# A change to a kernel

A Trainium2 kernel in raw Bass. Each change is traced through the code before it is run; then its result is given, and at the end why.

## The inputs

From the reference program:

~~~python
D_MODEL = 1024
BATCH = 1
SEQ = 512
DEPTH = 2
DEC_BATCH = 8
DEC_SEQ = 8
PAST_LEN = 1024
PAGE_SIZE = 128
HEAD_DIM = 64
POOL_WINDOWS = (2, 4, 8, 16)
POOL_GROUP = D_MODEL // 16
POOL_WIDTH = POOL_GROUP * len(POOL_WINDOWS)
POOL_BUF = max(POOL_WINDOWS) - 1
ATT_WIDTH = 3 * D_MODEL // 8
ATT_HEADS = ATT_WIDTH // HEAD_DIM
DILATED_GROUPS = ((128, 1), (512, 4), (2048, 16))
ATT_BUF = max(w for w, _ in DILATED_GROUPS)
ROPE_DIM = HEAD_DIM // 4
ROPE_THETA = 500000.0
NEG_INF = -1e30
RWKV_WIDTH = 3 * D_MODEL // 8
RWKV_HEADS = RWKV_WIDTH // HEAD_DIM
DECAY_LORA = 64
ICLR_LORA = 64
GATE_LORA = 128
RWKV_PROJ = 3 * RWKV_WIDTH + DECAY_LORA + ICLR_LORA + GATE_LORA
GN_EPS = HEAD_DIM * 1e-5
MIX_WIDTH = POOL_WIDTH + ATT_WIDTH + RWKV_WIDTH
IN_WIDTH = POOL_WIDTH + 3 * ATT_WIDTH + RWKV_PROJ
N_KEYS = 128
N_EXPERTS = N_KEYS * N_KEYS
PEER_HEADS = 8
PEER_TOPK = 16
PEER_QDIM = 256
PEER_BLOCK = 128
RMS_EPS = 1e-6
~~~

The reference program's inputs, by name, type and shape:

~~~text
x_prompt: float32 [1, 512, 1024]
x_sample: float32 [8, 8, 1024]
state_pool: float32 [2, 8, 15, 256]
cache_k: float32 [2, 8, 1024, 6, 64]
cache_v: float32 [2, 8, 1024, 6, 64]
state_shift: float32 [2, 8, 1408]
state_wkv: float32 [2, 8, 6, 64, 64]
norm1_g: float32 [2, 1024]
norm2_g: float32 [2, 1024]
final_g: float32 [1024]
w_in: float32 [2, 1024, 2816]
w_out: float32 [2, 1024, 1024]
pool_w: float32 [2, 4, 64, 64]
pool_scale: float32 [2, 256]
rwkv_mu: float32 [2, 1408]
rwkv_w0: float32 [2, 384]
rwkv_w_up: float32 [2, 64, 384]
rwkv_a0: float32 [2, 384]
rwkv_a_up: float32 [2, 64, 384]
rwkv_g_up: float32 [2, 128, 384]
rwkv_k_k: float32 [2, 384]
rwkv_k_a: float32 [2, 384]
rwkv_r_k: float32 [2, 6, 64]
rwkv_ln_w: float32 [2, 384]
rwkv_ln_b: float32 [2, 384]
peer_wq: float32 [2, 1024, 2048]
peer_subkeys: float32 [2, 8, 2, 128, 128]
peer_u: float32 [2, 16384, 1024]
peer_v: float32 [2, 16384, 1024]
~~~

## The kernel

This version passes the check below. Parts that the changes do not touch are left out, as marked.

~~~python
from contextlib import ExitStack, contextmanager
from collections import namedtuple
import numpy as np
import concourse.bass as bass
from concourse import mybir
F32 = mybir.dt.float32
F32R = mybir.dt.float32r
U32 = mybir.dt.uint32
BF16 = mybir.dt.bfloat16
ALU = mybir.AluOpType
ACT = mybir.ActivationFunctionType
X = mybir.AxisListType.X
P = 128
LAYERS = 2
D = 1024
KD = D // P
TP_, TS_ = 512, 64
T = TP_ + TS_
HALF = T // 2
NT = 5
# ... lines 21 to 37 left out
PH, TOPK = 8, 16
# ... lines 39 to 42 left out
TPAD = NT * P
EG = 2
# ... lines 45 to 53 left out
class Parts:
    pass
def sbuf(nc, name, shape, dt):
    return nc.sbuf_tensor(f"{name}_{next(_serial)}", shape, dt)
# ... lines 58 to 74 left out
            def _(sp):
                for sem in sems:
                    sp.sem_clear(sem)
def load_constants(nc, c):
    with stage(nc, "loaded") as (block, s):
        @block.sync
        def _(sp):
# ... lines 82 to 88 stand in the diff
        std = ctx.enter_context(sbuf(nc, "norm_std", [P, NT], F32))
        inv = ctx.enter_context(sbuf(nc, "norm_inv", [P, NT], F32))
        xn = ctx.enter_context(sbuf(nc, "norm_xn", [P, NT, D], F32))
# ... lines 92 to 98 stand in the diff
                    ins = nc.scalar.activation(junk[0:r, :], m.h[0:r, i, :], ACT.Square,
                                               accum_out=ssq[0:r, i:i + 1])
                    ins.then_inc(s.squares, 1)
# ... lines 102 to 104 left out
                    nc.scalar.activation(std[0:r, i:i + 1], ssq[0:r, i:i + 1], ACT.Sqrt).then_inc(s.rooted, 1)
                for n in range(2 * NT):
                    i, r, k = n // 2, ROWS[n // 2], 4 * (n % 2)
# ... lines 108 to 113 stand in the diff
                for i, r in enumerate(ROWS):
                    dve.wait_ge(s.squares, i + 1)
                    nc.vector.tensor_scalar(ssq[0:r, i:i + 1], ssq[0:r, i:i + 1], 1.0 / D, RMS_EPS,
# ... lines 117 to 122 left out
                def low(n):
                    i, r, k = n // 2, ROWS[n // 2], 4 * (n % 2)
                    dve.wait_ge(s.hi, n + 1)
                    nc.vector.tensor_tensor(m.x_lo[:, k:k + 4, i * P:i * P + r], xg[:, n % 2, :, 0:r],
                                            m.x_hi[:, k:k + 4, i * P:i * P + r].bitcast(F32), ALU.subtract
                                            ).then_inc(s.lo, 1)
                for n in range(2 * NT):
                    i, r, k = n // 2, ROWS[n // 2], 4 * (n % 2)
                    dve.wait_ge(s.turned, n + 1)
                    if n >= 2:
                        dve.wait_ge(s.lo, n - 1)
# ... lines 134 to 140 left out
            def _(pe):
                for n in range(2 * NT):
                    i, r = n // 2, ROWS[n // 2]
                    pe.wait_ge(s.scaled, i + 1)
                    if n >= 4:
                        pe.wait_ge(s.gained, n - 3)
                    for q in range(4):
                        k = 4 * (n % 2) + q
                        ins = nc.tensor.transpose(ps[:, n % 4, q, 0:r], xn[0:r, i, k * P:(k + 1) * P],
                                                  m.ident[0:r, 0:r])
                    ins.then_inc(s.turned, 1)
def three_passes(nc, out, w_hi, w_lo, x_hi, x_lo, first, last):
    nc.tensor.matmul(out, w_lo, x_hi, start=first, stop=False)
    nc.tensor.matmul(out, w_hi, x_lo, start=False, stop=False)
    return nc.tensor.matmul(out, w_hi, x_hi, start=False, stop=last)
def project(nc, m, w, blocks, out):
    odd = blocks % 2
    with ExitStack() as ctx:
        wb = ctx.enter_context(sbuf(nc, "proj_w", [P, 2, KD, P], F32))
        w_hi = ctx.enter_context(sbuf(nc, "proj_w_hi", [P, 2, KD, P], F32R))
        w_lo = ctx.enter_context(sbuf(nc, "proj_w_lo", [P, 2, KD, P], F32R))
        ps = ctx.enter_context(psum(nc, "proj_ps", [P, 4, 512], F32))
        with stage(nc, "even_in", "odd_in", "hi", "lo", "made", "copied_lo", "copied_hi") as (block, s):
            landed = (s.even_in, s.odd_in)
            @block.sync
            def _(sp):
                for j in range(2):
                    sp.dma_start(wb[:, j], w[j]).then_inc(landed[j], 16)
                def refill(i, j):
                    sp.wait_ge(s.lo, i * 2 + (j + 1))
                    sp.dma_start(wb[:, j], w[i * 2 + (2 + j)]).then_inc(landed[j], 16)
                with sp.Fori(0, blocks // 2 - 1) as i:
                    for j in range(2):
                        refill(i, j)
                if odd:
                    refill(blocks // 2 - 1, 0)
            @block.tensor
            def _(pe):
                def body(i, first, js=(0, 1)):
                    for j in js:
                        pe.wait_ge(s.lo, i * 2 + (j + 1))
                        for half in range(2):
# ... lines 183 to 188 left out
                            ins.then_inc(s.made, 1)
# ... lines 190 to 195 left out
            def _(act):
                def split(i, j, first=False):
                    act.wait_ge(landed[j], i * 16 + 16)
                    if not first:
                        act.wait_ge(s.made, i * 4 + (2 * j - 2))
                    nc.scalar.activation(w_hi[:, j], wb[:, j], ACT.Copy).then_inc(s.hi, 1)
                def copy(i, j):
                    act.wait_ge(s.made, i * 4 + (2 * j + 1))
                    nc.scalar.activation(out[:, bass.ds(i * 2 + j, 1), 0:HALF],
                                         ps[:, 2 * j:2 * j + 1, 0:HALF], ACT.Copy).then_inc(s.copied_lo, 1)
# ... lines 206 to 218 left out
            def _(dve):
                def split(i, j):
                    dve.wait_ge(s.hi, i * 2 + (j + 1))
                    nc.vector.tensor_tensor(w_lo[:, j], wb[:, j], w_hi[:, j].bitcast(F32),
                                            ALU.subtract).then_inc(s.lo, 1)
                def copy(i, j):
                    dve.wait_ge(s.made, i * 4 + (2 * j + 2))
                    nc.vector.tensor_copy(out[:, bass.ds(i * 2 + j, 1), HALF:T],
                                          ps[:, 2 * j + 1:2 * j + 2, 0:HALF]).then_inc(s.copied_hi, 1)
# ... lines 228 to 239 left out
def rotate(nc, m):
    with ExitStack() as ctx:
# ... lines 242 to 244 left out
        with stage(nc, "swapped", "mixed", "dve_step", "v_turned", "v_copied") as (block, s):
# ... lines 246 to 276 left out
            def _(act):
                for i, r in enumerate(ROWS):
                    act.wait_ge(s.v_turned, i + 1)
                    nc.scalar.activation(m.v_tok[0:r, i, :], vps[0:r, i % 2, 0:PAIRS * P], ACT.Copy).then_inc(s.v_copied, 1)
class Pooling:
# ... lines 282 to 284 left out
        def sb(name, shape):
            return ctx.enter_context(sbuf(nc, name, shape, F32))
# ... lines 287 to 293 left out
    def load(self, sp, s):
        m = self.m
        sp.dma_start(self.xs[:, :, :, 0:POOL_BUF].rearrange("p a b r -> p (a b) r"),
                     m.dram.state_pool[m.l]).then_inc(s.pool_in, 16)
        sp.dma_start(self.scale[:], m.dram.pool_scale[m.l]).then_inc(s.pool_in, 16)
        sp.dma_start(self.inv[:], m.dram.c_pool_inv).then_inc(s.pool_in, 16)
        sp.wait_ge(s.pool_zeroed, 1)
        for a in range(2):
            for o in range(2):
                sp.dma_start(self.w[64 * o:64 * o + 64, a, 64 * o:64 * o + 64],
                             m.dram.pool_w[m.l, 2 * a + o]).then_inc(s.pool_in, 16)
        sp.dma_start(m.dram.p_pool[m.l], m.proj[:, 0:2, TP_ - POOL_BUF:TP_]).then_inc(s.pool_stored, 16)
# ... lines 306 to 311 left out
    def means(self, pool, s):
# ... lines 313 to 323 left out
        for x, sums, other, wd in ((xp, self.sums_p, self.other_p, self.WP), (xs, self.sums_s, self.other_s, self.WS)):
            for a in range(2):
                for o in range(2):
# ... lines 327 to 330 left out
                    done, src, dst = 2, sums[:, a], other[:]
                    while done < win:
                        lo = 2 * done - 1
# ... lines 334 to 354 left out
def attend_prompt(nc, m):
    units = [(qt, h) for qt in range(4) for h in range(HEADS)]
    with ExitStack() as ctx:
        sm = ctx.enter_context(sbuf(nc, "att_s", [P, 2, TP_], F32))
        pr = ctx.enter_context(sbuf(nc, "att_p", [P, 2, TP_], F32))
# ... lines 360 to 368 left out
            def _(sp):
                sp.dma_start(lc[:], m.dram.count_prompt).then_inc(s.counts_in, 16)
                sp.dma_start(m.dram.out_k[m.l], m.proj[:, BK:BK + PAIRS, :]).then_inc(s.stored, 16)
                sp.dma_start(m.dram.out_v[m.l], m.proj[:, BV:BV + PAIRS, :]).then_inc(s.stored, 16)
                sp.wait_ge(s.stored, 32)
# ... lines 374 to 454 left out
def attend_sample(nc, m):
    R = HEADS * STEPS
    NKEYS = PAST + TS_
    NKB = PAST // P
    H3 = HEADS * HD
    with ExitStack() as ctx:
# ... lines 461 to 466 left out
        pr = ctx.enter_context(sbuf(nc, "dec_p", [R, 2, NKEYS], F32))
# ... lines 468 to 567 left out
            def _(pool):
                pooling.means(pool, s)
# ... lines 570 to 613 left out
def rwkv_prepare(nc, m, r):
    rw = m.proj_rw[:]
    halves = [(c, half, slice(half * HALF, (half + 1) * HALF)) for c in range(PAIRS) for half in range(2)]
    with ExitStack() as ctx:
# ... lines 618 to 629 left out
        with stage(nc, "loaded", "shifted", "stored", "dve_step", "act_step", "gates_in", "w_up", "w_read",
# ... lines 631 to 633 left out
            def _(sp):
                for dst, src in ((shift[:], m.dram.state_shift[m.l]), (mu[:], m.dram.rwkv_mu[m.l]), (vec[:], m.dram.rwkv_vec[m.l]),
                                 (wa_up[:], m.dram.rwkv_wa[m.l]), (g_up[:], m.dram.rwkv_g[m.l])):
                    sp.dma_start(dst, src).then_inc(s.loaded, 16)
                sp.dma_start(r.states[:], m.dram.state_wkv[m.l]).then_inc(s.states_in, 16)
                sp.wait_ge(s.lasts, 2)
                sp.dma_start(m.dram.p_shift[m.l], last_p[:]).then_inc(s.stored, 16)
                sp.dma_start(m.dram.s_shift[m.l], last_s[:]).then_inc(s.stored, 16)
                sp.wait_ge(s.states_in, 16)
                sp.wait_ge(s.stored, 32)
# ... lines 644 to 699 left out
            def _(pool):
                nc.gpsimd.memset(r.state[:], 0.0)
                for c in range(PAIRS):
                    pool.wait_ge(s.lengths, c + 1)
                    nc.gpsimd.tensor_tensor(r.kk[:, c, :], r.kk[:, c, :], sq[:, c, :], ALU.mult).then_inc(s.unit, 1)
            @block.vector
            def _(dve):
                st = Steps(dve, s.dve_step)
                def split(x, lo, hi):
# ... lines 709 to 768 left out
def rwkv_tile(nc, m, r, tile, w, masks, chunks):
# ... lines 770 to 776 left out
    with ExitStack() as ctx:
        def sb(name, shape):
            return ctx.enter_context(sbuf(nc, name, shape, F32))
        kr = sb("rt_kr", [P, PAIRS, 2, w])
        ki, bi = sb("rt_ki", [P, PAIRS, w]), sb("rt_bi", [P, PAIRS, w])
        ke, be, vs = sb("rt_ke", [P, PAIRS, w]), sb("rt_be", [P, PAIRS, w]), sb("rt_vs", [P, PAIRS, w])
# ... lines 783 to 804 left out
        with stage(nc, *names) as (block, s):
# ... lines 806 to 917 left out
            def _(pe):
# ... lines 919 to 991 left out
                else:
# ... lines 993 to 1002 left out
                    for h in range(HEADS):
# ... lines 1004 to 1007 left out
                        pe.wait_ge(s.u_in, h + 1)
# ... lines 1009 to 1022 left out
def rwkv_out(nc, m, r):
    NHT = NT * HEADS
    with ExitStack() as ctx:
# ... lines 1026 to 1030 left out
        with stage(nc, "stored", "centred", "squared", "varied", "rooted", "normed", "back", "scaled",
                   "dve_step") as (block, s):
            @block.sync
            def _(sp):
                sp.dma_start(m.dram.p_wkv[m.l], r.state[:]).then_inc(s.stored, 16)
                sp.dma_start(m.dram.s_wkv[m.l], r.states[:]).then_inc(s.stored, 16)
                sp.wait_ge(s.stored, 32)
# ... lines 1038 to 1056 left out
            def _(act):
                act.wait_ge(s.centred, 1)
                nc.scalar.activation(osq[:], o, ACT.Square).then_inc(s.squared, 1)
                act.wait_ge(s.varied, 1)
                nc.scalar.activation(stat[:, 2, :], stat[:, 1, :], ACT.Sqrt).then_inc(s.rooted, 1)
                for c in range(PAIRS):
                    act.wait_ge(s.back, c + 1)
                    for part, t in ((0, slice(0, TP_)), (1, slice(TP_, T))):
                        ins = nc.scalar.activation(m.mixed[:, 5 + c, t], ps[:, c, part, 0:t.stop - t.start],
                                                   ACT.Identity, bias=r.vec[:, GN_B, c:c + 1], scale=r.vec[:, GN_W, c:c + 1])
                    ins.then_inc(s.scaled, 1)
            @block.tensor
            def _(pe):
                pe.wait_ge(s.normed, 1)
                for c in range(PAIRS):
                    for i, rows in enumerate(ROWS):
                        ins = nc.tensor.transpose(ps[:, c, i // 4, (i % 4) * P:(i % 4) * P + rows],
                                                  r.o[0:rows, i, c * P:(c + 1) * P], m.ident[0:rows, 0:rows])
                    ins.then_inc(s.back, 1)
def rwkv(nc, m):
    with ExitStack() as ctx:
        def sb(name, shape):
            return ctx.enter_context(sbuf(nc, name, shape, F32))
# ... lines 1080 to 1093 left out
def mix_out(nc, m):
    with ExitStack() as ctx:
        w = ctx.enter_context(sbuf(nc, "out_w", [P, KD, D], F32))
        w_hi = ctx.enter_context(sbuf(nc, "out_w_hi", [P, KD, D], F32R))
        w_lo = ctx.enter_context(sbuf(nc, "out_w_lo", [P, KD, D], F32R))
# ... lines 1099 to 1101 left out
        with stage(nc, "loaded0", "loaded1", "hi", "lo", "made", "added") as (block, s):
            loaded = (s.loaded0, s.loaded1)
            @block.sync
            def _(sp):
                for n in range(2):
                    q = slice(4 * n, 4 * n + 4)
                    sp.dma_start(w[:, q], m.dram.w_out[m.l, :, q]).then_inc(loaded[n], 16)
            @block.scalar
            def _(act):
                for k in range(KD):
                    nc.scalar.activation(x_hi[:, k], m.mixed[:, k], ACT.Copy)
                    act.wait_ge(loaded[k // 4], 16)
                    nc.scalar.activation(w_hi[:, k], w[:, k], ACT.Copy).then_inc(s.hi, 1)
            @block.tensor
            def _(pe):
# ... lines 1117 to 1121 left out
                for k in range(KD):
                    pe.wait_ge(s.lo, k + 1)
                    for n in range(8):
                        ins = products(n, k)
                        if k == KD - 1:
                            ins.then_inc(s.made, 1)
                for n in range(8, 2 * NT):
# ... lines 1129 to 1131 left out
                    ins.then_inc(s.made, 1)
            @block.vector
            def _(dve):
                for k in range(KD):
                    dve.wait_ge(s.hi, k + 1)
                    nc.vector.tensor_tensor(x_lo[:, k], m.mixed[:, k], x_hi[:, k].bitcast(F32), ALU.subtract)
                    nc.vector.tensor_tensor(w_lo[:, k], w[:, k], w_hi[:, k].bitcast(F32),
                                            ALU.subtract).then_inc(s.lo, 1)
                for n in range(2 * NT):
                    i, half, rows = n // 2, n % 2, ROWS[n // 2]
                    dve.wait_ge(s.made, n + 1)
                    hh = m.h[0:rows, i, half * 512:(half + 1) * 512]
                    nc.vector.tensor_tensor(hh, hh, ps[0:rows, n % 8, :], ALU.add).then_inc(s.added, 1)
# ... lines 1145 to 1163 left out
    for lo, hi, width in CANDIDATES:
        n = (hi - lo) * width
        ins = nc.vector.tensor_tensor(
            r.cand[:, :, at:at + n].rearrange("p i (a b) -> p i a b", b=width),
            r.top[:, :, 0, lo:hi].unsqueeze(3).to_broadcast([P, NT, hi - lo, width]),
            r.top[:, :, 1, 0:width].unsqueeze(2).to_broadcast([P, NT, hi - lo, width]), ALU.add)
# ... lines 1170 to 1174 left out
def find_slots(nc, L, r, par):
# ... lines 1176 to 1181 left out
    L(nc.vector.tensor_scalar(a, r.shiftedf[:, 0], 1.0, 0.0, ALU.subtract, ALU.max))
# ... lines 1183 to 1189 left out
    L(nc.vector.tensor_tensor(start, start, start2, ALU.min))
    L(nc.vector.tensor_tensor(r.slot[:, 1], pf, start, ALU.subtract))
    for n in range(2):
# ... lines 1193 to 1205 stand in the diff
        r.spare = sb("rt_spare", [P, 2 * NT, NKEY])
        r.top = sb("rt_top", [P, NT, 2, TOPK])
        r.idx = sb("rt_idx", [P, NT, 2, TOPK], U32)
        r.idxf = [sb("rt_idxf", [P, NT, 2, TOPK], BF16) for _ in range(2)]
        r.cand, r.cand2 = sb("rt_cand", [P, NT, NCAND]), sb("rt_cand2", [P, NT, NCAND])
        r.best = sb("rt_best", [P, NT, TOPK])
        r.place = [sb("rt_place", [P, NT, TOPK], U32) for _ in range(2)]
        r.shifted, r.shiftedf = sb("rt_shift", [P, 2, NT * TOPK], U32), sb("rt_shiftf", [P, 2, NT * TOPK])
        r.dec = sb("rt_dec", [P, 4, NT * TOPK])
        r.slot = sb("rt_slot", [P, 2, NT * TOPK], BF16)
        r.slots = sb("rt_slots", [P, TOPK, NT * TOPK], BF16)
        r.eq, r.picked = (sb("rt_" + n, [P, 2, TOPK, NT * TOPK], BF16) for n in ("eq", "picked"))
        r.out = sb("rt_out", [P, 3, NT, PH, TOPK])
        gs = sb("rt_gs", [P, 2, NT * PH])
# ... lines 1220 to 1226 stand in the diff
                def _(sp):
                    if make is not None:
                        sp.dma_start(r.keys[:], m.dram.peer_keys[m.l, make]).then_inc(s.keys_in, 16)
                    if split is not None:
                        sp.dma_start(r.w[:], m.dram.peer_wq[m.l, bass.ds(split * 2, 2)]
                                     .rearrange("b p k c -> p b k c")).then_inc(s.w_in, 16)
                @block.tensor
                def _(pe):
                    if make is None:
                        return
                    w_hi, w_lo = r.w_hi[1 - par], r.w_lo[1 - par]
                    for j in range(2):
                        for half in range(2):
                            t = slice(half * HALF, (half + 1) * HALF)
                            for k in range(KD):
                                ins = three_passes(nc, r.q_ps[:, 2 * j + half, 0:HALF], w_hi[:, j, k, :],
                                                   w_lo[:, j, k, :], m.x_hi[:, k, t], m.x_lo[:, k, t],
                                                   k == 0, k == KD - 1)
# ... lines 1245 to 1250 stand in the diff
                                               start=True, stop=True)
                        if n % 4 == 3 or n == 2 * NT - 1:
                            ins.then_inc(s.scored, 1)
                @block.scalar
                def _(act):
                    if split is not None:
                        act.wait_ge(s.w_in, 16)
                        for j in range(2):
                            nc.scalar.activation(r.w_hi[par][:, j], r.w[:, j], ACT.Copy).then_inc(s.w_hi, 1)
                    if make is not None:
                        for n in range(4):
                            act.wait_ge(s.made, n + 1)
                            nc.scalar.activation(r.q[:, n // 2, (n % 2) * HALF:(n % 2 + 1) * HALF],
                                                 r.q_ps[:, n, 0:HALF], ACT.Copy).then_inc(s.q_in, 1)
                        for n in range(3):
                            c = slice(4 * n, min(4 * n + 4, 2 * NT))
                            act.wait_ge(s.scored, n + 1)
                            nc.scalar.activation(r.sc[1 - par][:, c, :], r.s_ps[:, c, :], ACT.Copy)
                @block.gpsimd
                def _(pool):
                    G = Steps(pool, s.pool_step).link
                    if look is not None:
                        pool.wait_ge(s.hot, 1)
# ... lines 1274 to 1280 left out
                    if split is not None:
                        for j in range(2):
                            pool.wait_ge(s.w_hi, j + 1)
                            nc.gpsimd.tensor_tensor(r.w_lo[par][:, j], r.w[:, j], r.w_hi[par][:, j].bitcast(F32),
                                                    ALU.subtract)
                    if look is not None:
                        for n in (TOPK // 2, TOPK // 4):
                            ins = nc.gpsimd.tensor_tensor(r.picked[:, :, 0:n], r.picked[:, :, 0:n],
                                                          r.picked[:, :, n:2 * n], ALU.add)
                            if n > TOPK // 4:
                                G(ins)
                        ins.then_inc(s.picked, 1)
                @block.vector
                def _(dve):
                    L = Steps(dve, s.dve_step).link
                    if look is not None:
# ... lines 1297 to 1306 stand in the diff
                            nc.vector.tensor_reduce(r.out[:, a, :, bass.ds(look, 1), :],
# ... lines 1308 to 1314 stand in the diff
            turn(i * 2 + 1, 1, make=i * 2 + 2, split=i * 2 + 3, look=i * 2)
            turn(i * 2 + 2, 0, make=i * 2 + 3, split=i * 2 + 4, look=i * 2 + 1)
        turn(PH - 3, 1, make=PH - 2, split=PH - 1, look=PH - 4)
        turn(PH - 2, 0, make=PH - 1, look=PH - 3)
        turn(PH - 1, 1, look=PH - 2)
        turn(None, 0, look=PH - 1)
        with stage(nc, "dve_step", "centred", "expd", "outs", "turned", "turned_in") as (block, s):
# ... lines 1322 to 1325 left out
            def _(act):
                act.wait_ge(s.centred, 1)
                nc.scalar.activation(score, score, ACT.Exp).then_inc(s.expd, 1)
                for i in range(NT):
                    act.wait_ge(s.turned, i + 1)
                    for n, dst in enumerate((i1T, i2T, gT)):
                        ins = nc.scalar.activation(dst[:, i * P:(i + 1) * P], bank(i)[:, n, :], ACT.Copy)
                    ins.then_inc(s.turned_in, 1)
            @block.vector
            def _(dve):
                st = Steps(dve, s.dve_step)
                L = st.link
                L(nc.vector.tensor_copy(gs[:, 0, :].unsqueeze(2), score[:, :, 0:1]))
                nc.vector.tensor_tensor(score, score, gs[:, 0, :].unsqueeze(2).to_broadcast([P, NT * PH, TOPK]),
                                        ALU.subtract).then_inc(s.centred, 1)
                dve.wait_ge(s.expd, 1)
                L(nc.vector.tensor_reduce(gs[:, 0, :], score, X, ALU.add))
                L(nc.vector.reciprocal(gs[:, 1, :], gs[:, 0, :]))
                nc.vector.tensor_tensor(score, score, gs[:, 1, :].unsqueeze(2).to_broadcast([P, NT * PH, TOPK]),
                                        ALU.mult).then_inc(s.outs, 1)
            @block.tensor
            def _(pe):
                pe.wait_ge(s.outs, 1)
                for i in range(NT):
                    if i >= 2:
                        pe.wait_ge(s.turned_in, i - 1)
                    for n in range(3):
                        ins = nc.tensor.transpose(bank(i)[:, n, :], r.out[:, n, i].rearrange("p h k -> p (h k)"),
                                                  m.ident[:])
                    ins.then_inc(s.turned, 1)
def gates(nc, m, i1T, i2T, gT):
# ... lines 1357 to 1359 left out
    with ExitStack() as ctx:
        a1 = ctx.enter_context(sbuf(nc, "g_a1", [P, 4, TB, P], F32))
        a2 = ctx.enter_context(sbuf(nc, "g_a2", [P, 4, TB, P], F32))
        dist = ctx.enter_context(sbuf(nc, "g_dist", [P, 2, P], F32))
# ... lines 1364 to 1370 stand in the diff
            def _(dve):
                with dve.Fori(0, T // (4 * TB)) as n:
                    for b in range(4):
                        dve.wait_ge(s.slots_free, n * 4 + (b + 1))
                        nc.vector.tensor_tensor(a2[:, b], m.iota[:].unsqueeze(1).to_broadcast([P, TB, P]),
                                                i2T[:, bass.ds(n * (4 * TB) + b * TB, TB)].unsqueeze(2)
                                                .to_broadcast([P, TB, P]), ALU.is_equal)
                        for j in range(ACT_TB, TB):
                            t = bass.ds(n * (4 * TB) + (b * TB + j), 1)
# ... lines 1380 to 1385 stand in the diff
                with pe.Fori(0, T // (4 * TB)) as n:
                    for b in range(4):
                        pe.wait_ge(s.hot, n * 4 + (b + 1))
                        pe.wait_ge(s.act_hot, n * 4 + (b + 1))
                        pe.wait_ge(s.banks_free, n * 4 + (b + 1))
# ... lines 1391 to 1393 left out
                        ins.then_inc(s.made, 1)
                        pe.wait_ge(s.made, n * 4 + b)
                        pe.sem_inc(s.slots_free, 1)
            @block.scalar
            def _(act):
                def hot(batch, slot, first=False):
                    act.wait_ge(s.slots_free, batch + 1)
                    if not first:
                        act.wait_ge(s.act_hot, batch)
                    for j in range(ACT_TB):
                        nc.scalar.activation(dist[:, j, :], m.iota[:], ACT.Abs,
                                             bias=i1T[:, bass.ds(batch * TB + j, 1)], scale=-1.0
                                             ).then_inc(s.act_step, 1)
                    for j in range(ACT_TB):
                        t = bass.ds(batch * TB + j, 1)
                        act.wait_ge(s.act_step, batch * ACT_TB + (j + 2))
                        ins = nc.scalar.activation(a1[:, slot, j, :], dist[:, j, :], ACT.Relu, bias=gT[:, t],
                                                   scale=ngT[:, t])
                    ins.then_inc(s.act_hot, 1)
                act.sem_inc(s.banks_free, 4)
                for k in range(BUFS):
                    act.sem_inc(unit_free[k], 16)
                nc.scalar.activation(ngT[:], gT[:], ACT.Copy, scale=-1.0).then_inc(s.act_step, 1)
                act.wait_ge(s.act_step, 1)
                hot(0, 0, True)
                with act.Fori(0, NU // BUFS) as n:
                    for k in range(BUFS):
                        act.wait_ge(unit_free[k], n * 16 + 16)
                        with act.Fori(0, NB // 4) as q:
                            for b in range(4):
                                hot(n * (BUFS * NB) + q * 4 + (k * NB + b + 1), (b + 1) % 4)
                                act.wait_ge(s.made, n * (BUFS * NB) + q * 4 + (k * NB + b + 1))
                                nc.scalar.activation(
                                    gst[:, k, :, bass.ds(q * (4 * TB) + b * TB, TB)].rearrange("p i t -> p t i"),
# ... lines 1428 to 1435 stand in the diff
                        sp.dma_start(m.dram.gate_dram[n * BUFS + k].rearrange("g p c -> p g c"),
                                     gst[:, k].rearrange("p (g e) t -> p g (e t)", e=EG)
                                     ).then_inc(unit_free[k], 16)
                for k in range(BUFS):
                    sp.wait_ge(unit_free[k], 16 * (NU // BUFS) + 16)
def experts(nc, m):
    with ExitStack() as ctx:
# ... lines 1443 to 1449 stand in the diff
        a_hi, a_lo = (sb("ex_a" + n, [P, 2, EG, T], F32R) for n in "hl")
        hp = ctx.enter_context(psum(nc, "ex_hp", [P, EG, 2, 512], F32))
        op = ctx.enter_context(psum(nc, "ex_op", [P, 2, 2, 512], F32))
        names = ["u_in0", "u_in1", "v_in0", "v_in1", "g_in0", "g_in1", "kept", "uh", "ul", "vh", "vl", "h_made",
                 "gelud", "gated", "ah", "al", "out_made", "added", "zeroed"]
        with stage(nc, *names) as (block, s):
            u_in, v_in, g_in = (s.u_in0, s.u_in1), (s.v_in0, s.v_in1), (s.g_in0, s.g_in1)
            @block.sync
            def _(sp):
# ... lines 1459 to 1465 stand in the diff
                                 m.dram.gate_dram[:, g].rearrange("u p c -> p u c")).then_inc(g_in[j], 16)
                    if not first:
                        sp.wait_ge(s.vl, g - 1)
                    sp.dma_start(v_raw[:, j], m.dram.peer_v[m.l, g]).then_inc(v_in[j], 16)
                    sp.dma_start(m.dram.s_k[m.l, g], m.dram.cache_k_kept[m.l, g]).then_inc(s.kept, 16)
                    sp.dma_start(m.dram.s_v[m.l, g], m.dram.cache_v_kept[m.l, g]).then_inc(s.kept, 16)
# ... lines 1472 to 1475 left out
                        load(i * 2 + j, j)
                sp.wait_ge(s.kept, 32 * NG)
            @block.tensor
            def _(pe):
                def first_product(g, j, first=False):
                    pe.wait_ge(s.ul, g + 1)
                    for e in range(EG):
                        if not first:
                            pe.wait_ge(s.gelud, g * EG + (e - 1))
                        for half in range(2):
# ... lines 1486 to 1492 stand in the diff
                    pe.wait_ge(s.al, g * EG + EG)
                    pe.wait_ge(s.vl, g + 1)
                    for n in range(KD):
                        if not (first and n < 2):
                            pe.wait_ge(s.added, g * KD + (n - 1))
                        for half in range(2):
                            t = slice(half * HALF, (half + 1) * HALF)
                            c = slice(n * P, (n + 1) * P)
                            for e in range(EG):
# ... lines 1502 to 1507 stand in the diff
                with pe.Fori(1, NG // 2) as i:
                    first_product(i * 2, 0)
# ... lines 1510 to 1514 left out
            def _(act):
                def split_u(g, j, turn, first=False):
# ... lines 1517 to 1523 stand in the diff
                    act.wait_ge(v_in[j], turn * 16 + 16)
                    if not first:
                        act.wait_ge(s.out_made, g * KD - KD)
                    nc.scalar.activation(v_hi[:, j], v_raw[:, j], ACT.Copy).then_inc(s.vh, 1)
                    for e in range(EG):
                        act.wait_ge(s.h_made, g * EG + (e + 1))
                        if not (first and j == 0):
                            act.wait_ge(s.al, g * EG + (e - 1))
                        nc.scalar.activation(a_raw[:, e, :].rearrange("p (a t) -> p a t", a=2),
# ... lines 1533 to 1539 stand in the diff
                    step(i * 2, 0, i)
                    step(i * 2 + 1, 1, i)
                step(NG - 2, 0, NG // 2 - 1)
                step(NG - 1, 1, NG // 2 - 1, last=True)
            @block.vector
# ... lines 1545 to 1551 stand in the diff
                    nc.vector.tensor_tensor(v_lo[:, j], v_raw[:, j], v_hi[:, j].bitcast(F32),
                                            ALU.subtract).then_inc(s.vl, 1)
                def add(g, ns):
                    for n in ns:
                        dve.wait_ge(s.out_made, g * KD + (n + 1))
                        a = acc[:, n, :].rearrange("p (a t) -> p a t", a=2)
                        nc.vector.tensor_tensor(a, a, op[:, n % 2, :, 0:HALF], ALU.add).then_inc(s.added, 1)
                def step(g, j, turn, first=False, last=False):
                    if not last:
                        split_u(g + 1, 1 - j)
                    dve.wait_ge(g_in[j], turn * 16 + 16)
                    for e in range(EG):
                        dve.wait_ge(s.gelud, g * EG + (e + 1))
# ... lines 1565 to 1568 left out
                        elif not first:
                            add(g - 1, (0,))
                        dve.wait_ge(s.ah, g * EG + (e + 1))
                        nc.vector.tensor_tensor(a_lo[:, j, e, :], a_raw[:, e, :], a_hi[:, j, e, :].bitcast(F32),
                                                ALU.subtract).then_inc(s.al, 1)
                    if not first:
# ... lines 1575 to 1581 stand in the diff
                    step(i * 2, 0, i)
                    step(i * 2 + 1, 1, i)
                step(NG - 2, 0, NG // 2 - 1)
                step(NG - 1, 1, NG // 2 - 1, last=True)
                add(NG - 1, range(KD))
# ... lines 1587 to 1589 left out
            def _(pe):
                for n in range(2 * NT):
                    i, rows = n // 2, ROWS[n // 2]
                    if n >= 4:
                        pe.wait_ge(s.added, n - 3)
                    for q in range(4):
                        ins = nc.tensor.transpose(ps[0:rows, n % 4, q * P:(q + 1) * P],
                                                  acc[:, 4 * (n % 2) + q, i * P:i * P + rows], m.ident[:])
                    ins.then_inc(s.turned, 1)
            @block.vector
            def _(dve):
                for n in range(2 * NT):
                    i, rows = n // 2, ROWS[n // 2]
                    dve.wait_ge(s.turned, n + 1)
                    hh = m.h[0:rows, i, (n % 2) * 512:(n % 2 + 1) * 512]
                    nc.vector.tensor_tensor(hh, hh, ps[0:rows, n % 4, :], ALU.add).then_inc(s.added, 1)
def final_norm(nc, m):
    with ExitStack() as ctx:
# ... lines 1608 to 1611 left out
        with stage(nc, "loaded", "squares", "eps_added", "rooted", "dve_step", "done", "stored") as (block, s):
            @block.sync
            def _(sp):
                sp.dma_start(g[:], m.dram.final_g).then_inc(s.loaded, 16)
                for i, r in enumerate(ROWS):
                    sp.wait_ge(s.done, i + 1)
                    sp.dma_start(m.dram.y[i * P:i * P + r, :], y[0:r, i, :]).then_inc(s.stored, 16)
                sp.wait_ge(s.stored, 16 * NT)
            @block.scalar
            def _(act):
                for i, r in enumerate(ROWS):
                    nc.scalar.activation(junk[0:r, :], m.h[0:r, i, :], ACT.Square,
                                         accum_out=st_[0:r, 0, i:i + 1]).then_inc(s.squares, 1)
                    act.wait_ge(s.squares, i + 1)
                for i, r in enumerate(ROWS):
                    act.wait_ge(s.eps_added, i + 1)
                    nc.scalar.activation(st_[0:r, 1, i:i + 1], st_[0:r, 0, i:i + 1], ACT.Sqrt).then_inc(s.rooted, 1)
            @block.vector
            def _(dve):
# ... lines 1631 to 1636 left out
                for i, r in enumerate(ROWS):
                    dve.wait_ge(s.rooted, i + 1)
                    st.link(nc.vector.reciprocal(st_[0:r, 2, i:i + 1], st_[0:r, 1, i:i + 1]))
                    nc.vector.scalar_tensor_tensor(out=y[0:r, i, :], in0=m.h[0:r, i, :], scalar=st_[0:r, 2, i:i + 1],
                                                   in1=g[0:r, :], op0=ALU.mult, op1=ALU.mult).then_inc(s.done, 1)
def program(nc, d):
    m = Parts()
    m.dram = namedtuple("Dram", sorted(d))(*(d[n] for n in sorted(d)))
    with ExitStack() as ctx:
        def sb(name, shape):
            return ctx.enter_context(sbuf(nc, name, shape, F32))
        m.h = sb("h", [P, NT, D])
        m.ident, m.iota = sb("ident", [P, P]), sb("iota", [P, P])
        m.g1, m.g2 = sb("g1", [P, KD]), sb("g2", [P, KD])
        with stage(nc, "loaded") as (block, s):
            @block.sync
            def _(sp):
                loads = [(m.h[:, 0:4, :], m.dram.x_prompt), (m.h[0:TS_, 4, :], m.dram.x_sample),
                         (m.ident[:], m.dram.c_ident), (m.iota[:], m.dram.c_iota)]
                for dst, src in loads:
                    sp.dma_start(dst, src).then_inc(s.loaded, 16)
                sp.wait_ge(s.loaded, 16 * len(loads))
        with nc.Fori(0, LAYERS) as l:
            m.l = l
            with ExitStack() as mixer:
# ... lines 1662 to 1670 left out
                with ExitStack() as pb:
                    m.proj_rw = pb.enter_context(sbuf(nc, "proj_rw", [P, NB_RW, T], F32))
                    with ExitStack() as pa:
                        m.proj = pa.enter_context(sbuf(nc, "proj", [P, BR, T], F32))
                        m.v_tok = pa.enter_context(sbuf(nc, "v_tok", [P, NT, HEADS * HD], F32))
                        with ExitStack() as rp:
# ... lines 1677 to 1683 left out
                            with ExitStack() as px:
                                m.x_hi, m.x_lo = (px.enter_context(sbuf(nc, n, [P, KD, T], F32R))
                                                  for n in ("x_hi", "x_lo"))
                                norm_transpose(nc, m, m.g1)
                                project(nc, m, m.dram.w_in[m.l, BR:NB_IN], NB_RW, m.proj_rw)
                                project(nc, m, m.dram.w_in[m.l, 0:BR], BR, m.proj)
                            rotate(nc, m)
                        attend_prompt(nc, m)
                        attend_sample(nc, m)
                    rwkv(nc, m)
# ... lines 1694 to 1703 stand in the diff
def _constants():
    c = {}
    c["c_ident"] = np.eye(P, dtype=np.float32)
# ... lines 1707 to 1724 left out
    half = HD // 8
# ... lines 1726 to 1797 left out
    for n, shape in _OUTS.items():
# ... lines 1799 to 1824 left out
~~~

## The check

Each version is built for the chip and then run in the instruction-level simulator with its race detector on. The run must end, and the outputs must be finite and agree with the reference within bounds. A version can fail by a data race, a semaphore race, a deadlock, NaN or inf, wrong values, a read of memory that it has not written, or a refusal by the build. The simulator fills memory that was never written with NaN and refuses most reads of bytes that still belong to an earlier tile.

## Change 1, to the kernel above

~~~diff
--- before.py
+++ after.py
@@ -82,7 +82,7 @@
             for n, (dst, src) in enumerate(c):
                 sp.dma_start(dst, src).then_inc(s.loaded, 16)
             sp.wait_ge(s.loaded, 16 * len(c))
-def norm_transpose(nc, m, gain):
+def norm_transpose(nc, m, gain, head=None):
     with ExitStack() as ctx:
         junk = ctx.enter_context(sbuf(nc, "norm_junk", [P, D], F32))
         ssq = ctx.enter_context(sbuf(nc, "norm_ssq", [P, NT], F32))
@@ -92,7 +92,18 @@
         xg = ctx.enter_context(sbuf(nc, "norm_xg", [P, 2, 4, P], F32))
         ps = ctx.enter_context(psum(nc, "norm_ps", [P, 4, 4, P], F32))
         with stage(nc, "squares", "eps_added", "rooted", "dve_step", "scaled", "turned", "gained", "hi",
-                   "lo") as (block, s):
+                   "lo", "w_in", "w_hi") as (block, s):
+            if head is not None:
+                @block.sync
+                def _(sp):
+                    sp.dma_start(head.w[:], m.dram.peer_wq[m.l, 0:2].rearrange("b p k c -> p b k c")
+                                 ).then_inc(s.w_in, 16)
+                @block.gpsimd
+                def _(pool):
+                    for j in range(2):
+                        pool.wait_ge(s.w_hi, j + 1)
+                        nc.gpsimd.tensor_tensor(head.w_lo[0][:, j], head.w[:, j], head.w_hi[0][:, j].bitcast(F32),
+                                                ALU.subtract)
             @block.scalar
             def _(act):
                 for i, r in enumerate(ROWS):
@@ -108,6 +119,10 @@
                     act.wait_ge(s.gained, n + 1)
                     nc.scalar.activation(m.x_hi[:, k:k + 4, i * P:i * P + r], xg[:, n % 2, :, 0:r],
                                          ACT.Copy).then_inc(s.hi, 1)
+                    if head is not None and n in (2, 5):
+                        j = n // 3
+                        act.wait_ge(s.w_in, 16)
+                        nc.scalar.activation(head.w_hi[0][:, j], head.w[:, j], ACT.Copy).then_inc(s.w_hi, 1)
             @block.vector
             def _(dve):
                 st = Steps(dve, s.dve_step)
@@ -1193,13 +1208,10 @@
         ins = nc.vector.tensor_tensor(r.eq[:, n], r.slot[:, n].unsqueeze(1).to_broadcast([P, TOPK, NT * TOPK]),
                                       r.slots[:], ALU.is_equal)
     return ins
-def route(nc, m, i1T, i2T, gT):
+def route(nc, m, r, i1T, i2T, gT):
     with ExitStack() as ctx:
         def sb(name, shape, dt=F32):
             return ctx.enter_context(sbuf(nc, name, shape, dt))
-        r = Parts()
-        r.w = sb("rt_w", [P, 2, KD, P])
-        r.w_hi, r.w_lo = ([sb("rt_w" + n, [P, 2, KD, P], F32R) for _ in range(2)] for n in "hl")
         r.keys = sb("rt_keys", [P, 2, NKEY])
         r.q = sb("rt_q", [P, 2, TPAD])
         r.sc = [sb("rt_sc", [P, 2 * NT, NKEY]) for _ in range(2)]
@@ -1220,7 +1232,7 @@
         r.q_ps = ctx.enter_context(psum(nc, "rt_qps", [P, 4, 512], F32))
         r.s_ps = ctx.enter_context(psum(nc, "rt_sps", [P, 12, NKEY], F32))
         tps = ctx.enter_context(psum(nc, "rt_tps", [P, 3, P], F32))
-        names = ["w_in", "keys_in", "w_hi", "made", "q_in", "scored", "hot", "picked", "dve_step", "pool_step"]
+        names = ["w_in", "keys_in", "w_hi", "made", "q_in", "scored", "hot", "picked", "padded", "dve_step", "pool_step"]
         def turn(find, par, make=None, split=None, look=None):
             with stage(nc, *names) as (block, s):
                 @block.sync
@@ -1245,6 +1257,8 @@
                             ins.then_inc(s.made, 1)
                     pe.wait_ge(s.keys_in, 16)
                     pe.wait_ge(s.q_in, 4)
+                    if find is None:
+                        pe.wait_ge(s.padded, 1)
                     for n in range(2 * NT):
                         i, a = n // 2, n % 2
                         ins = nc.tensor.matmul(r.s_ps[:, n, :], r.q[:, a, i * P:(i + 1) * P], r.keys[:, a, :],
@@ -1297,10 +1311,10 @@
                         find_slots(nc, L, r, 1 - par).then_inc(s.hot, 1)
                     if find is not None:
                         top_keys(nc, L, r, find, par)
-                    elif look is None and make is None:
+                    elif look is None:
                         nc.vector.memset(r.q[:, :, T:TPAD], 0.0)
                         nc.vector.tensor_copy(r.slots[:], m.iota[:, 0:TOPK].unsqueeze(2)
-                                              .to_broadcast([P, TOPK, NT * TOPK]))
+                                              .to_broadcast([P, TOPK, NT * TOPK])).then_inc(s.padded, 1)
                     if look is not None:
                         dve.wait_ge(s.picked, 1)
                         for a in range(2):
@@ -1308,7 +1322,6 @@
                                                     r.picked[:, a, 0:TOPK // 4]
                                                     .rearrange("p n (i k) -> p i k n", k=TOPK),
                                                     X, ALU.add)
-        turn(None, 0, split=0)
         turn(None, 1, make=0, split=1)
         turn(0, 0, make=1, split=2)
         with nc.Fori(0, (PH - 3) // 2) as i:
@@ -1364,7 +1377,8 @@
         ngT = ctx.enter_context(sbuf(nc, "g_minus", [P, TPAD], F32))
         gst = ctx.enter_context(sbuf(nc, "g_stage", [P, BUFS, NKEY, UNIT], F32))
         ps = ctx.enter_context(psum(nc, "g_ps", [P, 4, TB, P], F32))
-        names = ["hot", "act_hot", "act_step", "slots_free", "made", "banks_free", "moved", "unit_free0", "unit_free1", "unit_free2"]
+        names = ["hot", "act_hot", "act_step", "slots_free", "made", "banks_free", "moved", "unit_free0", "unit_free1", "unit_free2", "u_in",
+                 "u_hi"]
         with stage(nc, *names) as (block, s):
             unit_free = (s.unit_free0, s.unit_free1, s.unit_free2)
             @block.vector
@@ -1380,6 +1394,8 @@
                             ins = nc.vector.tensor_scalar(a1[:, b, j, :], m.iota[:], i1T[:, t], gT[:, t],
                                                           ALU.is_equal, ALU.mult)
                         ins.then_inc(s.hot, 1)
+                dve.wait_ge(s.u_hi, 1)
+                nc.vector.tensor_tensor(m.u_lo0[:], m.u_raw0[:], m.u_hi0[:].bitcast(F32), ALU.subtract)
             @block.tensor
             def _(pe):
                 pe.sem_inc(s.slots_free, 3)
@@ -1428,8 +1444,11 @@
                                     ps[:, b], ACT.Copy).then_inc(s.banks_free, 1)
                         act.wait_ge(s.banks_free, n * (BUFS * NB) + ((k + 1) * NB + 4))
                         act.sem_inc(s.moved, 1)
+                act.wait_ge(s.u_in, 16)
+                nc.scalar.activation(m.u_hi0[:], m.u_raw0[:], ACT.Copy).then_inc(s.u_hi, 1)
             @block.sync
             def _(sp):
+                sp.dma_start(m.u_raw0[:], m.dram.peer_uT[m.l, 0]).then_inc(s.u_in, 16)
                 with sp.Fori(0, NU // BUFS) as n:
                     for k in range(BUFS):
                         sp.wait_ge(s.moved, n * BUFS + (k + 1))
@@ -1443,7 +1462,8 @@
         def sb(name, shape, dt=F32):
             return ctx.enter_context(sbuf(nc, name, shape, dt))
         acc = sb("ex_acc", [P, KD, T])
-        u_raw, u_hi, u_lo = (sb("ex_u" + n, [P, 2, KD, EG * P], dt) for n, dt in (("", F32), ("h", F32R), ("l", F32R)))
+        u_raw = [m.u_raw0, sb("ex_u", [P, KD, EG * P])]
+        u_hi, u_lo = ([first, sb("ex_u" + n, [P, KD, EG * P], F32R)] for n, first in (("h", m.u_hi0), ("l", m.u_lo0)))
         v_raw, v_hi, v_lo = (sb("ex_v" + n, [P, 2, EG, D], dt) for n, dt in (("", F32), ("h", F32R), ("l", F32R)))
         gb = sb("ex_g", [P, 2, NU, EG, UNIT])
         a_raw = sb("ex_a", [P, EG, T])
@@ -1459,7 +1479,8 @@
                 def load(g, j, first=False):
                     if not first:
                         sp.wait_ge(s.ul, g - 1)
-                    sp.dma_start(u_raw[:, j], m.dram.peer_uT[m.l, g]).then_inc(u_in[j], 16)
+                    if not (first and j == 0):
+                        sp.dma_start(u_raw[j][:], m.dram.peer_uT[m.l, g]).then_inc(u_in[j], 16)
                     if not first:
                         sp.wait_ge(s.gated, g * EG - EG)
                     sp.dma_start(gb[:, j].rearrange("p u e t -> p u (e t)"),
@@ -1486,7 +1507,7 @@
                             t = slice(half * HALF, (half + 1) * HALF)
                             c = slice(e * P, (e + 1) * P)
                             for k in range(KD):
-                                ins = three_passes(nc, hp[:, e, half, 0:HALF], u_hi[:, j, k, c], u_lo[:, j, k, c],
+                                ins = three_passes(nc, hp[:, e, half, 0:HALF], u_hi[j][:, k, c], u_lo[j][:, k, c],
                                                    m.x_hi[:, k, t], m.x_lo[:, k, t], k == 0, k == KD - 1)
                         ins.then_inc(s.h_made, 1)
                 def second_product(g, j, first=False):
@@ -1502,6 +1523,8 @@
                                 ins = three_passes(nc, op[:, n % 2, half, 0:HALF], v_hi[:, j, e, c], v_lo[:, j, e, c],
                                                    a_hi[:, j, e, t], a_lo[:, j, e, t], e == 0, e == EG - 1)
                         ins.then_inc(s.out_made, 1)
+                for done, n in ((s.u_in0, 16), (s.uh, 1), (s.ul, 1)):
+                    pe.sem_inc(done, n)
                 first_product(0, 0, True)
                 first_product(1, 1)
                 second_product(0, 0, True)
@@ -1517,7 +1540,7 @@
                     act.wait_ge(u_in[j], turn * 16 + 16)
                     if not first:
                         act.wait_ge(s.h_made, g * EG - EG)
-                    nc.scalar.activation(u_hi[:, j], u_raw[:, j], ACT.Copy).then_inc(s.uh, 1)
+                    nc.scalar.activation(u_hi[j][:], u_raw[j][:], ACT.Copy).then_inc(s.uh, 1)
                 def step(g, j, turn, first=False, last=False):
                     if not last:
                         split_u(g + 1, 1 - j, turn + j, first and j == 0)
@@ -1533,7 +1556,6 @@
                                              hp[:, e, :, 0:HALF], ACT.Gelu).then_inc(s.gelud, 1)
                         act.wait_ge(s.gated, g * EG + (e + 1))
                         nc.scalar.activation(a_hi[:, j, e, :], a_raw[:, e, :], ACT.Copy).then_inc(s.ah, 1)
-                split_u(0, 0, 0, True)
                 step(0, 0, 0, first=True)
                 step(1, 1, 0, first=True)
                 with act.Fori(1, NG // 2 - 1) as i:
@@ -1545,7 +1567,7 @@
             def _(dve):
                 def split_u(g, j):
                     dve.wait_ge(s.uh, g + 1)
-                    nc.vector.tensor_tensor(u_lo[:, j], u_raw[:, j], u_hi[:, j].bitcast(F32),
+                    nc.vector.tensor_tensor(u_lo[j][:], u_raw[j][:], u_hi[j][:].bitcast(F32),
                                             ALU.subtract).then_inc(s.ul, 1)
                 def split_v(g, j):
                     dve.wait_ge(s.vh, g + 1)
@@ -1575,7 +1597,6 @@
                         add(g - 1, range(1, KD))
                 nc.vector.memset(acc[:], 0.0).then_inc(s.zeroed, 1)
                 dve.wait_ge(s.zeroed, 1)
-                split_u(0, 0)
                 step(0, 0, 0, first=True)
                 step(1, 1, 0)
                 with dve.Fori(1, NG // 2 - 1) as i:
@@ -1694,10 +1715,18 @@
                 mix_out(nc, m)
             with ExitStack() as peer:
                 m.x_hi, m.x_lo = (peer.enter_context(sbuf(nc, n, [P, KD, T], F32R)) for n in ("x_hi", "x_lo"))
-                norm_transpose(nc, m, m.g2)
+                def peer_sb(name, shape, dt, ctx=peer):
+                    return ctx.enter_context(sbuf(nc, name, shape, dt))
+                m.u_raw0 = peer_sb("ex_u", [P, KD, EG * P], F32)
+                m.u_hi0, m.u_lo0 = (peer_sb("ex_u" + n, [P, KD, EG * P], F32R) for n in "hl")
                 with ExitStack() as pi:
-                    i1T, i2T, gT = (pi.enter_context(sbuf(nc, n, [P, TPAD], F32)) for n in ("i1T", "i2T", "gT"))
-                    route(nc, m, i1T, i2T, gT)
+                    i1T, i2T, gT = (peer_sb(n, [P, TPAD], F32, pi) for n in ("i1T", "i2T", "gT"))
+                    with ExitStack() as pr:
+                        r = Parts()
+                        r.w = peer_sb("rt_w", [P, 2, KD, P], F32, pr)
+                        r.w_hi, r.w_lo = ([peer_sb("rt_w" + n, [P, 2, KD, P], F32R, pr) for _ in range(2)] for n in "hl")
+                        norm_transpose(nc, m, m.g2, r)
+                        route(nc, m, r, i1T, i2T, gT)
                     gates(nc, m, i1T, i2T, gT)
                 experts(nc, m)
         final_norm(nc, m)
~~~

### Trace

1. Hunks in order.
- `norm_transpose` gains `head`, semaphores `w_in` and `w_hi`, an SP load of `head.w`, a Pool subtract into `head.w_lo[0]`, and two ACT copies into `head.w_hi[0]`.
- `route` receives `r`. `r.w`, `r.w_hi` and `r.w_lo` move to the caller. Semaphore `padded` is new, and PE waits on it when `find is None`.
- The DVE filler branch becomes `elif look is None`, and its copy increments `padded`. `turn(None, 0, split=0)` is removed.
- `gates` adds `u_in` and `u_hi`, loads `m.u_raw0`, copies it to `m.u_hi0`, and subtracts into `m.u_lo0`.
- `experts` turns `u_raw`, `u_hi`, `u_lo` into lists of two. SP skips the first u load. PE increments `u_in0` by 16, `uh` by 1 and `ul` by 1. ACT and DVE drop `split_u` for group 0.
- `program` allocates the u buffers, `r`, and the moved weights.

2. Does the head split in the norm finish, and does it use the right bytes? SP issues `head.w[:] <- peer_wq[m.l, 0:2]` with no earlier wait; the removed turn used `bass.ds(0, 2)`, the same blocks. ACT at n = 2 has j = 2 // 3 = 0, and at n = 5 has j = 5 // 3 = 1. Each waits `w_in >= 16`, the full DMA count. Pool waits `w_hi >= 1`, then 2. The waits form no cycle: SP depends on nobody, and nothing in the norm waits for Pool. Operands are SBUF only, so Pool is legal. The first norm passes `head=None`, so none of the extra instructions exist there. Closed.

3. First turn: `turn(None, 1, make=0, split=1)`. PE reads `r.w_hi[1 - par]` = index 0, filled in the norm stage; ACT and Pool write index 1. SP overwrites `r.w` after the norm stage has ended. Two stages separate producer and consumer, as between any two turns. No conflict is left here.

4. Who fills the query padding now? `r.s_ps` for i = 4 reads `r.q[:, a, 512:640]`. ACT writes columns 0:576; DVE memsets 576:640, disjoint. PE waits `q_in >= 4` and `padded >= 1`. The increment sits on the `r.slots` copy, behind the memset on the same engine. The Trainium skill's VectorE page says that a next op does not start until the pipe has emptied, but warns that this is no fence for a same-engine read. Here the reader is PE, which waits for the later 1280-element copy to complete. The small memset, 128 elements, is then long done.
Later turns: `turn(0, 0, ...)` has find = 0, so no padded wait; the loop and tail turns with `make` have `find` set. `turn(None, 0, look=PH-1)` has `make is None`, so PE returns first, and `look` is not None, so the memset does not recur. `r.slots` is first read by a look turn, later. Closed on both sides.

5. Gates. SP issues the `m.u_raw0` load before its loop; ACT after its loop waits `u_in >= 16`, copies to `u_hi0`, increments `u_hi`; DVE after its loop waits `u_hi >= 1` and subtracts. SP depends on nobody for the load, so no deadlock. The buffers are allocated in `peer`, outside `pi`, so they outlive gates. The last DVE write carries no increment; its readers are in the next stage.

6. Space. The u buffers add 3 × 8192 = 24576 bytes in route and gates. In route: h 20480, ident and iota 1024, gains 64, x 36864, u 24576, i1T/i2T/gT 7680, weights 40960, and about 50 KiB of route tiles: near 178 KiB. In gates the constants TB and UNIT are left out. If TB is 4 and UNIT is 64, the sum is 90688 + 16384 + 1024 + 2560 + 98304 = 208960 bytes against about 208 KiB, so that case fits. A UNIT of 96 would already exceed the limit without the new 24576 bytes. Experts holds the same bytes as before, only split. No refusal shows.

7. Experts, data side. Group 0's u_hi and u_lo were made in gates. ACT `step(0, 0, 0, first=True)` calls `split_u(1, 1, 0, True)`: `u_in1 >= 16`, supplied by `load(1, 1)`. `step(1, 1, 0)` calls `split_u(2, 0, 1)`: `u_in0 >= 32`, being PE's 16 plus the DMA's 16, and `h_made >= 2`, so `u_hi[0]` is free. DVE `split_u(1, 1)` waits `uh >= 2`, which needs both PE's and ACT's increment. PE `first_product(1)` waits `ul >= 2`, both needed. Values stay right.

8. Which increment meets each wait? Previously `uh` came from ACT alone and `ul` from DVE alone, so count n named group n - 1. Now `ul` has PE's `pe.sem_inc(done, n)` and DVE's increment for group 1. Are they ordered? DVE's chain: ACT waits only `u_in1 >= 16`, increments `uh`; DVE waits `uh >= 2`, which takes PE's `uh` increment, then increments `ul`. PE issues `uh` before `ul`, in the order `(s.u_in0, 16), (s.uh, 1), (s.ul, 1)`. So DVE's `ul` increment follows PE's `uh`, yet nothing makes it follow PE's `ul`.

9. Does some wait sit between the two values? On SP, `load(2, 0)` executes `sp.wait_ge(s.ul, g - 1)`, that is `ul >= 1`. SP's earlier `load(0, 0)` and `load(1, 1)` are first loads without these waits. Hence `ul >= 1` can be met by PE's increment or by DVE's for group 1. The data released, `u_raw[0]`, is harmless either way, since it was last read in gates. Still, the wait has two possible sources that nothing orders. PE's own `ul >= 1` in `first_product(0)` is covered by its program order.

10. The same on the others. `uh` has PE's and ACT's increments unordered, but the first wait is `uh >= 2`, needing both. `u_in0`: the DMA for group 2 is issued after `ul >= 1`; if DVE's increment met it, PE's `u_in0` increment is still earlier through `uh`. Later rounds: ACT's `split_u(2)` waits `h_made >= 2`, after all PE increments, so from then on counts are unambiguous. Only the SP wait in step 9 is exposed.

11. Weighing. Data flow, padding, space and progress hold; values would be right. The fault that stands is the unordered pair of `ul` increments from PE and DVE with SP's `ul >= 1` between them, a semaphore race by definition. The doubt is whether the detector judges possible orders or only the one that ran, since PE's increment will normally come far earlier. The forecast is a semaphore race in `experts`.

Verdict before the run: it fails with a semaphore race (chance of passing: 37 in 100).

### Result

The version failed with a semaphore race.

~~~text
SemaphoreRace: DVE (I-9137) increments semaphore 229:ul_482 from 1 to 2 and is not ordered after SP (I-9804)'s wait for it >= 1, which can be met by PE (I-8111) (incremented it to 1) and also by this update: on hardware the wait may pass after either.
~~~

## Trying a fix

Steps 8 and 9 found it: PE (I-8111) raises `ul` to 1, DVE (I-9137) raises it from 1 to 2, and SP (I-9804) waits for 1 in `load(2, 0)`. The repair must order DVE's increment after PE's; issuing PE's `uh` last does so.

~~~diff
--- before.py
+++ after.py
@@ -1524,5 +1524,5 @@
                                                    a_hi[:, j, e, t], a_lo[:, j, e, t], e == 0, e == EG - 1)
                         ins.then_inc(s.out_made, 1)
-                for done, n in ((s.u_in0, 16), (s.uh, 1), (s.ul, 1)):
+                for done, n in ((s.u_in0, 16), (s.ul, 1), (s.uh, 1)):
                     pe.sem_inc(done, n)
                 first_product(0, 0, True)
~~~

DVE raises `ul` for group 1 only after `uh >= 2`, which needs PE's `uh`, now issued behind its `ul`. SP's `ul >= 1` can then be met by PE alone. The lowest wait on `uh` is for 2 and needs both sources; ACT's wait for 32 on `u_in0` needs PE's 16 and the DMA. Counts and space stay as they were. A later fault hidden by this stop is the remaining risk, and a small one. Chance of passing: 91 in 100.

The patched version passed the check.

The run confirms that issuing PE's `uh` increment last ends the report, and the simulator shows no other fault; the patched version was not run on a chip. The patch cures the fault and gives up no part of the change. "The repair must order DVE's increment after PE's" is too narrow: ordering it after SP's wait would also do.

## Why change 1 failed

For a wait for at least a count, an increment that it did not count is safe when ordered after the wait or after the increments that it counted. The message applies the first half; the pass bears out the second. Before the change DVE made all `ul` increments, so its program order supplied this.

A chip would likely take no harm (not run): the wait releases `m.u_raw0`, whose readers ended in `gates`, and every later use needs both counts.

The trace in hindsight. Steps 8 and 9 decided it, and both hold. Step 6 is right in "A UNIT of 96 would already exceed the limit without the new 24576 bytes": on its own terms `gst` grows by 49152 bytes, so 208960 becomes 258112, and without the 24576 it is 233536, above the limit of about 208 KiB. Step 6 assumed TB and UNIT, which are left out, and the route sum was rough; the patched version, with the same buffers, passed and settles the space. The result settles step 11's doubt: the checker judges possible orders, not only the one that ran. Step 3's "Two stages separate producer and consumer" is false: in the printed lines the norm's stage and the first turn follow one another, and one stage boundary orders them, as between two turns; the step's conclusion stands.

To carry over. When removed work is replaced by a bare semaphore increment, put it on the engine that makes the later increments of that semaphore, or make those increments wait for something issued after it, or order them after the waits between the two values. Check every such wait, including waits whose data is harmless.
